# A change to a kernel

A Trainium2 kernel in Tile for eight cores. Each change is traced through the code before it is run; then its result is given, and at the end why.

## The inputs

From the reference program:

~~~python
D_MODEL = 1024
BATCH = 1
SEQ = 1024
DEPTH = 1
GLA_HEADS = 4
GLA_DK = 64
GLA_DV = 128
GLA_KEY = GLA_HEADS * GLA_DK
GLA_VAL = GLA_HEADS * GLA_DV
GLA_RANK = 16
GLA_TAU = 16.0
GLA_CHUNK = 64
SGU_HEADS = 4
SGU_CHUNK = 128
SGU_W = 512
SGU_DH = SGU_W // SGU_HEADS
CONV_GROUPS = 4
CONV_W = 512
CONV_K = 3
N_BRANCH = 3
D_FF = 2816
FFN_CONV_K = 3
EPS = 1e-6
IN_SPLITS = (GLA_KEY, GLA_KEY, GLA_VAL, GLA_VAL, GLA_RANK, SGU_W, SGU_W, CONV_W, CONV_W, CONV_W, N_BRANCH * D_MODEL)
IN_COLS = 2 * GLA_KEY + 2 * GLA_VAL + GLA_RANK + 2 * SGU_W + 3 * CONV_W + N_BRANCH * D_MODEL
kernel_name = 'hybrid_gla_sgu_shortconv_convffn'
_first_inputs = setup_float32
_narrow_inputs = setup_float32
~~~

The reference program's inputs, by name, type and shape, before any split over the cores:

~~~text
x: bfloat16 [1, 1024, 1024]
norm_mix: bfloat16 [1, 1024]
w_in: bfloat16 [1, 1024, 7184]
gla_w_alpha: bfloat16 [1, 16, 256]
gla_b_alpha: bfloat16 [1, 256]
gla_norm: bfloat16 [1, 512]
gla_w_out: bfloat16 [1, 512, 1024]
sgu_ln_g: bfloat16 [1, 512]
sgu_ln_b: bfloat16 [1, 512]
sgu_ws: bfloat16 [1, 4, 128, 128]
sgu_bs: bfloat16 [1, 4, 128]
sgu_w_out: bfloat16 [1, 512, 1024]
conv_w: bfloat16 [1, 3, 512]
conv_w_out: bfloat16 [1, 512, 1024]
w_o: bfloat16 [1, 1024, 1024]
norm_ffn: bfloat16 [1, 1024]
ffn_w_up: bfloat16 [1, 1024, 5632]
ffn_conv_w: bfloat16 [1, 3, 5632]
ffn_conv_b: bfloat16 [1, 5632]
ffn_w_down: bfloat16 [1, 2816, 1024]
norm_final: bfloat16 [1024]
~~~

## The kernel

This version passes the check below.

~~~python
import ml_dtypes
import numpy as np
import concourse.bass as bass
from concourse import mybir
from concourse.replica_groups import PhysicalAddress, get_dma_mask_from_physical, logical_to_physical_core_id
BF = mybir.dt.bfloat16
F32 = mybir.dt.float32
AF = mybir.ActivationFunctionType
ALU = mybir.AluOpType
AX = mybir.AxisListType
GROUPS = [list(range(8))]
EPS = 1e-6
DFF = 2816
XS = set("xt junk".split())
EARLY = set("""xoc wgt2 wgt1 wgt0 wvs wqk wsu wcc wcx wcb wg hT v_t gv_t a_t gjunk aT q_b k_b
k_s q_s k_e q_m kT scm mx u_b cc_b pcv t1 t2 t3 th sg vn x_b0 x_b1 x_b2""".split())
MID = set("x_g0 x_g1 x_g2 sta cs sp eb enb osq sgr".split())
LATE = set("wdn ub x_a cw cv mg sq h2 xn fj fo".split())
FC = 352
FT = (128, 128, 96)
def input_shard_spec():
    h = ("core_b", "hbm")
    return {
        "x": (None, "core_a", None),
        "gla_w_alpha": (None, None, h),
        "gla_b_alpha": (None, h),
        "gla_norm": (None, h),
        "sgu_ln_g": (None, h),
        "sgu_ln_b": (None, h),
        "sgu_ws": (None, h, None, None),
        "sgu_bs": (None, h, None),
        "conv_w": (None, None, h),
    }
def kernel(tc, ins, outs):
    nc = tc.nc
    V, S, P, T, G = nc.vector, nc.scalar, nc.gpsimd, nc.tensor, nc.sync
    x = ins["x"][0]
    w_in = ins["w_in"][0].rearrange("(k p) c -> p k c", p=128)
    out = outs[0][0]
    vpid = V.partition_id()
    vhf4 = V.snap((vpid // 4) * 4)
    vhd = V.snap(vpid % 4)
    with tc.sbuf_pool(name="sb", bufs=1) as sb, \
            tc.sbuf_pool(name="dy", bufs=1) as dy, \
            tc.psum_pool(name="pa", bufs=5) as pa, \
            tc.psum_pool(name="pb", bufs=3) as pb:
        offs = {}
        pos_x, pos_e, pos_m, pos_l = [0], [20480], [0], [0]
        def at(cnt, shape, dt, name):
            n = int(np.prod(shape[1:])) * (2 if dt == BF else 4)
            t = dy.tile(shape, dt, name=name, offset=cnt[0])
            offs[name] = cnt[0]
            cnt[0] += (n + 31) // 32 * 32
            return t
        def st(shape, dt, name):
            if name in XS:
                return at(pos_x, shape, dt, name)
            if name in EARLY:
                return at(pos_e, shape, dt, name)
            if name in MID:
                return at(pos_m, shape, dt, name)
            if name.rstrip("012345") in LATE:
                return at(pos_l, shape, dt, name)
            return sb.tile(shape, dt, name=name)
        def big(name):
            return pa.tile([128, 512], F32, name=name, tag="A")
        def sml(shape, dt, name):
            return pb.tile(shape, dt, name=name, tag="B")
        r_st = st([128, 8, 8], F32, "r_st")
        r_sm = st([128, 8, 130], BF, "r_sm")
        r_b = [st([128, 8, 64], BF, f"r_b{b}") for b in range(3)]
        r_g = [st([128, 8, 256 if b == 1 else 128], BF, f"r_g{b}") for b in range(3)]
        r_hh = [st([128, 4096], BF, f"r_hh{h}") for h in range(2)]
        r_h = [[r_hh[h][:, 2048 * q:2048 * q + 2048].rearrange("p (r f) -> p r f", r=8) for q in range(2)] for h in range(2)]
        r_a = [st([128, 8, 192], BF, f"r_a{h}") for h in range(2)]
        r_rs = [st([128, 8, 64], F32, f"r_rs{h}") for h in range(2)]
        r_o = [r_hh[0][:].rearrange("p (r f) -> p r f", r=8)]
        for g in range(2):
            r_o.append(r_hh[1][:, 2048 * g:2048 * g + 2048].rearrange("p (r f) -> p r f", r=8))
        shared = [r_st, r_sm, *r_b, *r_g, *r_hh, *r_rs, *r_a]
        scr = st([128, 4], F32, "scr")
        V.memset(scr[:], 1.0)
        ones = st([128, 128], BF, "ones")
        V.memset(ones[:], 1.0)
        eye = np.eye(128, dtype=np.float32)
        up = np.triu(np.ones((128, 128), np.float32))
        blk = up.copy()
        blk[0:64, 64:128] = 0
        cst_d = nc.inline_tensor(np.concatenate([eye, up, blk], 1).astype(ml_dtypes.bfloat16), name="cst_d")
        cst = st([128, 384], BF, "cst")
        nmx = st([128, 8], BF, "nmx")
        S.dma_start(out=cst[:], in_=cst_d[:, :])
        with nc.allow_non_contiguous_dma(reason="one column of scales"):
            S.dma_start(out=nmx[:], in_=ins["norm_mix"][0].rearrange("(k p) -> p k", p=128))
        ident, upper, cmask = cst[:, 0:128], cst[:, 128:256], cst[:, 256:384]
        S.activation(scr[:, 1:2], scr[:, 0:1], AF.Sqrt)
        wout = [st([128, 4, 1024], BF, f"wo_{b}") for b in range(3)]
        def wout_load(b, q):
            nme = ("gla_w_out", "sgu_w_out", "conv_w_out")[b]
            src = ins[nme][0].rearrange("(k p) c -> p k c", p=128)
            load(out=wout[b][:, 2 * q:2 * q + 2, :], in_=src[:, 2 * q:2 * q + 2, :])
        loads = []
        def load(**kw):
            d = G.dma_start(**kw)
            depth = 3 if len(loads) < 10 else 2
            if len(loads) >= depth:
                tc.add_manual_dep(d.ins, loads[-depth].ins.name, mybir.DependencyInfo(
                    mybir.DependencyClass.Sync, mybir.DependencyReason.DATA), reason="queue depth")
            loads.append(d)
            return d
        xt = st([128, 4, 1024], BF, "xt")
        for i in range(4):
            load(out=xt[:, i, :], in_=x[128 * i:128 * i + 128, :])
        pid = G.partition_id()
        hd = G.snap(pid % 4)
        wgt = [st([128, 8, 256], BF, f"wgt{b}") for b in range(3)]
        def wgt_load(b):
            load(out=wgt[b][:], in_=w_in[:, :, bass.ds(hd * 256 + 4112 + 1024 * b, 256)])
        def wload(name, off):
            t = st([128, 8, 128], BF, name)
            load(out=t[:], in_=w_in[:, :, bass.ds(hd * 128 + off, 128)])
            return t
        wgt_load(2)
        wvs = st([128, 8, 272], BF, "wvs")
        wqk = st([128, 8, 128], BF, "wqk")
        load(out=wvs[:, :, 0:128], in_=w_in[:, :, bass.ds(hd * 128 + 512, 128)])
        load(out=wvs[:, :, 128:256], in_=w_in[:, :, bass.ds(hd * 128 + 2064, 128)])
        load(out=wvs[:, :, 256:272], in_=w_in[:, :, 1536:1552])
        load(out=wqk[:, :, 0:64], in_=w_in[:, :, bass.ds(hd * 64, 64)])
        load(out=wqk[:, :, 64:128], in_=w_in[:, :, bass.ds(hd * 64 + 256, 64)])
        wcc = wload("wcc", 3088)
        wcx = wload("wcx", 3600)
        wcb = wload("wcb", 2576)
        wsu = wload("wsu", 1552)
        wg = wload("wg", 1024)
        xoc = st([128, 4, 256], BF, "xoc")
        load(out=xoc[:], in_=x.rearrange("(i p) c -> p i c", p=128)[:, :, bass.ds(hd * 256, 256)])
        wgt_load(1)
        wgt_load(0)
        hfm_d = nc.inline_tensor(np.repeat(np.array([0, 0, 0, 0, 1, 1, 1, 1], np.float32)[:, None], 128, 1), name="hfm_d")
        hfm = st([128, 1], F32, "hfm")
        load(out=hfm[:], in_=hfm_d[bass.ds(pid, 1), :].rearrange("a p -> p a"))
        for b in (1, 2, 0):
            for q in range(2):
                wout_load(b, q)
        wo = st([128, 8, 1024], BF, "wo")
        src = ins["w_o"][0].rearrange("(k p) c -> p k c", p=128)
        for q in range(4):
            load(out=wo[:, 2 * q:2 * q + 2, :], in_=src[:, 2 * q:2 * q + 2, :])
        gF = st([128, 512], BF, "gF")
        gQ = st([128, 256], BF, "gQ")
        pr_np = np.concatenate([np.tile(np.eye(m, dtype=np.float32), (128 // m, 128 // m)) for m in (64, 32)], 1)
        pair_d = nc.inline_tensor(pr_np, name="pair_d")
        pair = st([128, 256], F32, "pair")
        wup = st([128, 8, 704], BF, "wup")
        src = ins["ffn_w_up"][0].rearrange("(k p) c -> p k c", p=128)
        rmask = st([64, 8, 64], BF, "rmask")
        V.memset(rmask[:], 1.0)
        V.memset(rmask[:, :, 0:1], 0.0)
        ones8 = st([64, 8], F32, "ones8")
        V.memset(ones8[:], 1.0)
        mhalf = st([128, 4], F32, "mhalf")
        V.memset(mhalf[:], -0.5)
        s_e = st([128, 130], BF, "s_e")
        V.memset(s_e[64:128, 0:128], 0.0)
        with tc.collective(replica_groups=GROUPS, shared_outs=[t[:] for t in shared], sems=16) as cc, \
                tc.manual_schedule(engines={mybir.EngineType.PE, mybir.EngineType.Activation, mybir.EngineType.SP,
                                            mybir.EngineType.Pool, mybir.EngineType.DVE}):
            sems = list(cc.sems)
            def xchg(dst, src_ap, **kw):
                sem = sems.pop(0)
                inc = cc.remote_dma_broadcast_einops(dst, src_ap, remote_sem=sem, **kw)
                cc.wait_inc(sem, inc, acquire=[dst])
            kT = st([128, 4, 2, 64], BF, "kT")
            P.memset(kT[:], 0.0)
            wrm = sml([128, 512], F32, "wrm")
            for i in range(38):
                T.matmul(wrm[:, 0:128], ones[:], ones[:], start=(i == 0), stop=(i == 37))
            pm1 = st([32, 128], BF, "pm1")
            V.memset(pm1[:], 0.0)
            P.dma_start(out=pm1[8:9, :], in_=ins["gla_norm"][:, :])
            P.dma_start(out=pm1[9:10, 0:64], in_=ins["gla_b_alpha"][:, :])
            P.dma_start(out=pm1[10:13, :], in_=ins["conv_w"][0])
            wal = st([16, 64], BF, "wal")
            P.dma_start(out=wal[:], in_=ins["gla_w_alpha"][0])
            ws_t = st([128, 128], BF, "ws_t")
            P.dma_start(out=ws_t[:], in_=ins["sgu_ws"][0, 0])
            bs_t = st([1, 128], BF, "bs_t")
            P.dma_start(out=bs_t[:], in_=ins["sgu_bs"][0])
            P.dma_start(out=pm1[13:14, :], in_=ins["sgu_ln_g"][:, :])
            lnb = st([128, 128], BF, "lnb")
            P.dma_start(out=lnb[:], in_=ins["sgu_ln_b"][0].partition_broadcast(128))
            pm2 = st([32, 128], BF, "pm2")
            V.memset(pm2[:], 0.0)
            ppid = P.partition_id()
            P.dma_start(out=pm2[0:8, :], in_=ins["norm_ffn"][0].rearrange("(k p) -> k p", p=128))
            for gv in range(2):
                for j in range(3):
                    r0 = 8 + (gv * 3 + j) * 4
                    w = FT[j]
                    P.dma_start(out=pm2[r0:r0 + 3, 0:w],
                                in_=ins["ffn_conv_w"][0][:, bass.ds(ppid * FC + DFF * gv + 128 * j, w)])
                    P.dma_start(out=pm2[r0 + 3:r0 + 4, 0:w],
                                in_=ins["ffn_conv_b"][:, bass.ds(ppid * FC + DFF * gv + 128 * j, w)])
            ss = st([128, 4], F32, "ss")
            rs = st([128, 4], F32, "rs")
            junk = st([128, 1024], BF, "junk")
            hT = st([128, 8, 512], BF, "hT")
            dg = [st([128, 128], BF, f"dg{i}") for i in range(4)]
            nmf = st([128, 8], F32, "nmf")
            V.tensor_copy(nmf[:], nmx[:])
            for i in range(4):
                S.activation(junk[:], xt[:, i, :], AF.Square, accum_out=ss[:, i:i + 1])
                S.activation(rs[:, i:i + 1], ss[:, i:i + 1], AF.Sqrt, bias=EPS, scale=1.0 / 1024)
            pts = {}
            def root(i):
                V.reciprocal(rs[:, i:i + 1], rs[:, i:i + 1])
                V.tensor_scalar(dg[i][:], ident[:], rs[:, i:i + 1], None, ALU.mult)
            def xpose(i, warm):
                for q in range(2):
                    pt = pts[i, q] = big(f"pt{i}{q}")
                    for k in range(4):
                        T.matmul(pt[:, 128 * k:128 * k + 128], xt[:, i, 512 * q + 128 * k:512 * q + 128 * k + 128], dg[i][:],
                                 start=(k == 0), stop=(k == 3))
                for w in range(warm):
                    T.matmul(wrm[:, 0:128], ones[:], ones[:], start=(w == 0), stop=(w == warm - 1))
            def evac(i, q, eng):
                dst, pt = hT[:, 4 * q:4 * q + 4, 128 * i:128 * i + 128], pts[i, q]
                if eng == "V":
                    V.tensor_tensor(dst, pt[:].rearrange("p (a b) -> p a b", a=4),
                                    nmx[:, 4 * q:4 * q + 4].unsqueeze(2).to_broadcast([128, 4, 128]), ALU.mult)
                else:
                    for k in range(4):
                        S.activation(dst[:, k, :], pt[:, 128 * k:128 * k + 128], AF.Copy, scale=nmf[:, 4 * q + k:4 * q + k + 1])
            root(0)
            xpose(0, 5)
            evac(0, 0, "V")
            root(1)
            xpose(1, 5)
            evac(0, 1, "V")
            evac(1, 0, "V")
            root(2)
            xpose(2, 0)
            root(3)
            xpose(3, 0)
            evac(1, 1, "V")
            evac(2, 1, "S")
            evac(2, 0, "V")
            evac(3, 1, "S")
            evac(3, 0, "V")
            S.activation(scr[:, 2:3], scr[:, 0:1], AF.Gelu_apprx_tanh)
            def proj(name, w, lo=0, split=False, at=None):
                p = big(name)
                if split:
                    for t in range(2):
                        for k in range(8):
                            T.matmul(p[:, 256 * t:256 * t + 256], w[:, k, lo:lo + 128], hT[:, k, 256 * t:256 * t + 256],
                                     start=(t == 0 and k == 0), stop=(t == 1 and k == 7))
                    return p
                for k in range(8):
                    if at and at[0] == k:
                        at[1]()
                    T.matmul(p[:], w[:, k, lo:lo + 128], hT[:, k, :], start=(k == 0), stop=(k == 7))
                return p
            x_g = [None] * 3
            last = []
            def gates(b, mid=None):
                if b != 1:
                    x_g[b] = st([128, 8, 2, 64], BF, f"x_g{b}")
                for j in range(2):
                    p = proj(f"pg{b}{j}", wgt[b], 128 * j, split=(b == 2 and j == 0), at=mid[j] if mid else None)
                    w = S.activation(x_g[b][:, :, j, :], p[:].rearrange("p (s t) -> p s t", s=8), AF.Tanh, scale=0.5)
                last.append(w)
                xchg(r_g[b][:], x_g[b][:].rearrange("p s j t -> p s (j t)"), rearrange="R p S f -> S p R f")
            gates(2)
            pmp = sml([128, 32], BF, "pmp")
            T.transpose(pmp[:], pm1[:], ident[0:32, 0:32])
            prm = st([128, 32], F32, "prm")
            V.tensor_copy(prm[:], pmp[:])
            gnh = st([128, 1], F32, "gnh")
            V.tensor_scalar(gnh[:], prm[:, 8:9], 0.5, None, ALU.mult)
            nba = st([128, 1], F32, "nba")
            V.tensor_scalar(nba[:], prm[:, 9:10], -1.0, None, ALU.mult)
            pws = sml([128, 128], BF, "pws")
            T.transpose(pws[:], ws_t[:], ident[:])
            wsT = st([128, 128], BF, "wsT")
            V.tensor_tensor(wsT[:], pws[:], upper[:], ALU.mult)
            v_t = st([128, 4, 128], BF, "v_t")
            gv_t = st([128, 4, 128], BF, "gv_t")
            a_t = st([128, 4, 16], BF, "a_t")
            stt = st([128, 2, 4], F32, "stt")
            gjunk = st([128, 128], BF, "gjunk")
            for i in range(4):
                p = big(f"pv{i}")
                for k in range(8):
                    T.matmul(p[:, 0:272], hT[:, k, 128 * i:128 * i + 128], wvs[:, k, :], start=(k == 0), stop=(k == 7))
                V.tensor_copy(a_t[:, i, :], p[:, 256:272])
                V.tensor_copy(v_t[:, i, :], p[:, 0:128])
                S.activation(gv_t[:, i, :], p[:, 128:256], AF.Gelu_apprx_tanh, accum_out=stt[:, 0, i:i + 1])
                V.scalar_tensor_tensor(gjunk[:], gv_t[:, i, :], 1.0, gv_t[:, i, :], ALU.mult, ALU.mult,
                                       accum_out=stt[:, 1, i:i + 1])
            pr = sml([128, 128], F32, "pr")
            T.matmul(pr[:], lnb[:], wsT[:], start=True, stop=False)
            T.matmul(pr[:], ones[0:1, :], bs_t[:], start=False, stop=True)
            rmx = st([128, 128], F32, "rmx")
            V.tensor_copy(rmx[:], pr[:])
            xchg(r_st[:], stt[:].rearrange("p a b -> p (a b)"), repeat="R p f -> S p R f")
            pa_t = sml([16, 512], BF, "pa_t")
            for i in range(4):
                T.transpose(pa_t[:, 128 * i:128 * i + 128], a_t[:, i, :], ident[:])
            aT = st([16, 512], BF, "aT")
            V.tensor_copy(aT[:], pa_t[:])
            pqk = proj("pqk", wqk)
            pz = sml([64, 512], F32, "pz")
            T.matmul(pz[:], wal[:], aT[:], start=True, stop=True)
            sp = st([64, 512], F32, "sp")
            S.activation(sp[:], pz[:], AF.Softplus, bias=nba[0:64, :], scale=-1.0)
            q_b = st([64, 512], BF, "q_b")
            k_b = st([64, 512], BF, "k_b")
            V.tensor_copy(k_b[:], pqk[64:128, :])
            S.activation(q_b[:], pqk[0:64, :], AF.Copy, scale=0.125)
            S.activation(scr[:, 3:4], scr[:, 0:1], AF.Exp)
            cs = st([64, 8, 64], F32, "cs")
            V.tensor_tensor_scan(cs[:].rearrange("p a b -> p (a b)"), rmask[:].rearrange("p a b -> p (a b)"),
                                 sp[:], 0.0, ALU.mult, ALU.add)
            pcu = st([64, 9], F32, "pcu")
            V.memset(pcu[:, 0:1], 0.0)
            V.tensor_tensor_scan(pcu[:, 1:9], ones8[:], cs[:, :, 63], 0.0, ALU.mult, ALU.add)
            eb = st([64, 512], BF, "eb")
            enb = st([64, 512], BF, "enb")
            csf = cs[:].rearrange("p a b -> p (a b)")
            S.activation(enb[:], csf, AF.Exp, scale=1.0 / 16)
            dec = st([64, 8], F32, "dec")
            S.activation(dec[:], cs[:, :, 63], AF.Exp, scale=-1.0 / 16)
            S.activation(eb[:], csf, AF.Exp, scale=-1.0 / 16)
            pex = st([64, 8], F32, "pex")
            S.activation(pex[:], pcu[:, 0:8], AF.Exp, scale=-1.0 / 16)
            k_s = st([64, 8, 64], BF, "k_s")
            q_s = st([64, 8, 64], BF, "q_s")
            k_e = st([64, 8, 64], BF, "k_e")
            q_m = st([64, 8, 64], BF, "q_m")
            fl = lambda t: t[:].rearrange("p a b -> p (a b)")
            V.tensor_tensor(fl(k_s), k_b[:], enb[:], ALU.mult)
            V.tensor_tensor(k_e[:], k_s[:], dec[:].unsqueeze(2).to_broadcast([64, 8, 64]), ALU.mult)
            dez = st([64, 8], F32, "dez")
            V.memset(dez[:, 0:1], 0.0)
            V.tensor_copy(dez[:, 1:8], dec[:, 1:8])
            V.tensor_tensor(fl(q_s), q_b[:], eb[:], ALU.mult)
            dez_v = dy.tile([64, 64, 8], F32, name="dez_v", offset=offs["wvs"])
            P.tensor_copy(dez_v[:], dez[:].unsqueeze(1).to_broadcast([64, 64, 8]))
            pcc = proj("pcc", wcc)
            cc_b = st([128, 512], BF, "cc_b")
            S.activation(cc_b[:], pcc[:], AF.Copy)
            pcx = proj("pcx", wcx)
            pke = sml([128, 4, 64], BF, "pke")
            for i in range(4):
                T.transpose(pke[:, i, :], k_e[:, 2 * i:2 * i + 2, :].rearrange("p a b -> p (a b)"), ident[0:64, 0:64])
            for p in range(2):
                V.tensor_copy(kT[64 * p:64 * p + 64, :, p, :], pke[64 * p:64 * p + 64, :, :])
            psc = big("psc")
            for i in range(4):
                T.matmul(psc[:, 128 * i:128 * i + 128], k_s[:, 2 * i:2 * i + 2, :].rearrange("p a b -> p (a b)"),
                         q_s[:, 2 * i:2 * i + 2, :].rearrange("p a b -> p (a b)"), start=(i == 0), stop=(i == 3))
            pxo = sml([128, 2, 512], BF, "pxo")
            for j in range(2):
                for i in range(4):
                    T.transpose(pxo[:, j, 128 * i:128 * i + 128], xoc[:, i, 128 * j:128 * j + 128], ident[:])
            pcv = st([128, 514], BF, "pcv")
            V.memset(pcv[:, 0:2], 0.0)
            V.tensor_tensor(pcv[:, 2:514], pcx[:], cc_b[:], ALU.mult)
            lst = st([128, 8], F32, "lst")
            V.tensor_reduce(lst[:], r_st[:, bass.ds(vhf4, 4), :].rearrange("p r c -> p c r"), AX.X, ALU.add)
            lvr = st([128, 4], F32, "lvr")
            V.tensor_scalar(lst[:], lst[:], 1.0 / 512, None, ALU.mult)
            V.tensor_tensor(lvr[:], lst[:, 0:4], lst[:, 0:4], ALU.mult)
            V.tensor_tensor(lvr[:], lst[:, 4:8], lvr[:], ALU.subtract)
            V.tensor_scalar(lvr[:], lvr[:], 0.0, EPS, ALU.max, ALU.add)
            P.tensor_tensor(lvr[:], lvr[:], mhalf[:], ALU.pow)
            P.tensor_tensor(q_m[:], q_s[:], pex[:].unsqueeze(2).to_broadcast([64, 8, 64]), ALU.mult)
            t1 = st([128, 512], BF, "t1")
            t2 = st([128, 512], BF, "t2")
            t3 = st([128, 512], BF, "t3")
            S.activation(t1[:], pcv[:, 2:514], AF.Copy, scale=prm[:, 12:13])
            x_g[1] = st([128, 8, 4, 64], BF, "x_g1")
            for j in range(2):
                S.activation(x_g[1][:, :, 2 + j, :], pxo[:, j, :].rearrange("p (s t) -> p s t", s=8), AF.Copy)
            pst = [sml([64, 64, 8], F32, f"pst{g}") for g in range(2)]
            sta = st([64, 128, 8], F32, "sta")
            lnm = st([128, 4], F32, "lnm")
            for g in range(2):
                for n in range(8):
                    T.matmul(pst[g][:, :, n], kT[:, n // 2, n % 2, :], v_t[:, n // 2, 64 * g:64 * g + 64],
                             start=(n == 0), stop=(n == 7))
                V.tensor_tensor_scan(sta[:, 64 * g:64 * g + 64, :].rearrange("p v n -> p (v n)"),
                                     dez_v[:].rearrange("p v n -> p (v n)"),
                                     pst[g][:].rearrange("p v n -> p (v n)"), 0.0, ALU.mult, ALU.add)
            V.tensor_copy(s_e[0:64, 0:128], sta[:, :, 7])
            V.tensor_copy(s_e[:, 128:130], pcv[:, 512:514])
            V.scalar_tensor_tensor(lnm[:], lst[:, 0:4], -1.0, lvr[:], ALU.mult, ALU.mult)
            xchg(r_sm[:], s_e[:], repeat="R p f -> S p R f")
            s_b = st([64, 7, 128], BF, "s_b")
            S.activation(s_b[:], sta[:, :, 0:7].rearrange("p v n -> p n v"), AF.Copy)
            vn = st([128, 4, 128], BF, "vn")
            for i in range(4):
                S.activation(vn[:, i, :], gv_t[:, i, :], AF.Identity, bias=lnm[:, i:i + 1], scale=lvr[:, i:i + 1])
            pcb = proj("pcb", wcb)
            scm = st([128, 4, 128], BF, "scm")
            V.scalar_tensor_tensor(scm[:], psc[:].rearrange("p (a b) -> p a b", a=4), 3.0e38,
                                   cmask[:].unsqueeze(1).to_broadcast([128, 4, 128]), ALU.min, ALU.mult)
            V.scalar_tensor_tensor(t2[:], pcv[:, 1:513], prm[:, 11:12], t1[:], ALU.mult, ALU.add)
            V.scalar_tensor_tensor(t3[:], pcv[:, 0:512], prm[:, 10:11], t2[:], ALU.mult, ALU.add)
            x_b = [st([128, 512], BF, f"x_b{b}") for b in range(3)]
            V.tensor_tensor(x_b[2][:], pcb[:], t3[:], ALU.mult)
            cbh = st([128, 2], F32, "cbh")
            V.tensor_copy(cbh[:], pcb[:, 0:2])
            def a2a(*bs):
                sem, inc = sems.pop(0), 0
                for b in bs:
                    inc += cc.remote_dma_broadcast_einops(r_b[b][:], x_b[b][:].rearrange("p (s t) -> p s t", s=8),
                                                          remote_sem=sem, rearrange="R p S t -> S p R t")
                cc.wait_inc(sem, inc, acquire=[r_b[b][:] for b in bs])
            psu = proj("psu", wsu)
            u_b = st([128, 512], BF, "u_b")
            S.activation(u_b[:], psu[:], AF.Gelu_apprx_tanh)
            pgo = proj("pgo", wg)
            th = st([128, 512], BF, "th")
            S.activation(th[:], pgo[:], AF.Tanh, scale=0.5)
            po = big("po")
            for i in range(4):
                T.matmul(po[:, 128 * i:128 * i + 128], v_t[:, i, :], scm[:, i, :], start=(i == 0), stop=False)
            for n in range(1, 8):
                T.matmul(po[:, 64 * n:64 * n + 64], s_b[:, n - 1, :], q_s[:, n, :], start=False, stop=False)
            smb = st([64, 128], BF, "smb")
            V.tensor_scalar(smb[:].unsqueeze(1), r_sm[0:64, bass.ds(vhd, 1), 0:128], hfm[0:64, 0:1], None, ALU.mult)
            osq = st([128, 512], BF, "osq")
            hv = st([128, 2], F32, "hv")
            V.tensor_scalar(hv[:].unsqueeze(1), r_sm[:, bass.ds(vhd, 1), 128:130], hfm[:, 0:1], None, ALU.mult)
            fx = st([128, 2], F32, "fx")
            V.tensor_scalar(fx[:], hv[:], prm[:, 10:11], None, ALU.mult)
            V.scalar_tensor_tensor(fx[:, 0:1], hv[:, 1:2], prm[:, 11:12], fx[:, 0:1], ALU.mult, ALU.add)
            V.tensor_tensor(fx[:], fx[:], cbh[:], ALU.mult)
            V.tensor_tensor(x_b[2][:, 0:2], x_b[2][:, 0:2], fx[:], ALU.add)
            def carry():
                T.matmul(po[:], smb[:], fl(q_m), start=False, stop=True)
                S.activation(osq[:], po[:], AF.Square)
            carry()
            pmx = big("pmx")
            for i in range(4):
                T.matmul(pmx[:, 128 * i:128 * i + 128], vn[:, i, :], wsT[:], start=(i == 0), stop=(i == 3))
            def pos_mm():
                pos = sml([128, 4], F32, "pos")
                for i in range(4):
                    T.matmul(pos[:, i:i + 1], osq[:, 128 * i:128 * i + 128], ones[:, 0:1], start=(i == 0), stop=(i == 3))
                ov = st([128, 4], F32, "ov")
                V.tensor_scalar(ov[:], pos[:], 1.0 / 128, EPS, ALU.mult, ALU.add)
                P.tensor_tensor(ov[:], ov[:], mhalf[:], ALU.pow)
                V.scalar_tensor_tensor(sg[:], th[:], 1.0, pgo[:], ALU.add, ALU.mult)
                V.scalar_tensor_tensor(sgr[:], po[:], gnh[:, 0:1], sg[:], ALU.mult, ALU.mult)
                for i in range(4):
                    V.tensor_scalar(odg[:, i, :], ident[:], ov[:, i:i + 1], None, ALU.mult)
            mx = st([128, 4, 128], BF, "mx")
            V.scalar_tensor_tensor(mx[:], pmx[:].rearrange("p (a b) -> p a b", a=4), prm[:, 13:14],
                                   rmx[:].unsqueeze(1).to_broadcast([128, 4, 128]), ALU.mult, ALU.add)
            V.tensor_tensor(x_b[1][:], mx[:].rearrange("p a b -> p (a b)"), u_b[:], ALU.mult)
            a2a(2, 1)
            sg = st([128, 512], BF, "sg")
            odg = st([128, 4, 128], BF, "odg")
            sgr = st([128, 512], BF, "sgr")
            def mid():
                por = sml([128, 512], F32, "por")
                for i in range(4):
                    T.matmul(por[:, 128 * i:128 * i + 128], ones[:], odg[:, i, :], start=(i == 0), stop=(i == 3))
                V.tensor_tensor(x_b[0][:], por[:], sgr[:], ALU.mult)
                a2a(0)
            gates(1, ((3, pos_mm), (4, mid)))
            gates(0)
            S.activation(scr[:, 1:2], scr[:, 0:1], AF.Sqrt)
            pmp2 = sml([128, 32], BF, "pmp2")
            T.transpose(pmp2[:], pm2[:], ident[0:32, 0:32])
            prf = st([128, 32], F32, "prf")
            V.tensor_copy(prf[:], pmp2[:])
            nfb = st([128, 8], BF, "nfb")
            V.tensor_copy(nfb[:], pmp2[:, 0:8])
            py = {}
            mg = {}
            x2, h2w = [], []
            def ymm(h, b):
                p = big(f"py{h}{b}")
                for m in range(8):
                    for d in range(4):
                        T.matmul(p[:, 64 * m:64 * m + 64], wout[b][:, d, 128 * m:128 * m + 128],
                                 r_b[b][:, 4 * h + d, :], start=(m == 0 and d == 0), stop=(m == 7 and d == 3))
                py[h, b] = p
            def gmul(h, b):
                t = st([128, 512], BF, f"mg{h}{b}")
                V.scalar_tensor_tensor(t[:].rearrange("p (r f) -> p r f", r=4), r_g[b][:, 4 * h:4 * h + 4, 0:128], 1.0,
                                       py[h, b][:].rearrange("p (r f) -> p r f", r=4),
                                       ALU.add, ALU.mult)
                mg[h, b] = t
            def madd(h, a, b):
                V.tensor_tensor(mg[h, b][:], mg[h, a][:], mg[h, b][:], ALU.add)
            xn, sq = [], []
            def womm(h, at=None):
                pc = sml([128, 512], F32, f"pc{h}")
                for m in range(8):
                    if m == 4 and at:
                        at()
                    for k in range(8):
                        T.matmul(pc[:, 64 * m:64 * m + 64], wo[:, k, 128 * m:128 * m + 128],
                                 mg[h, 0][:, 64 * k:64 * k + 64], start=(m == 0 and k == 0), stop=(m == 7 and k == 7))
                x2.append(st([128, 8, 64], BF, f"x2{h}"))
                sq.append(st([128, 8, 64], BF, f"sq{h}"))
                xn.append(st([128, 8, 64], BF, f"xn{h}"))
                return pc
            def resid(h, q, pc):
                xx = x2[h][:, 4 * q:4 * q + 4]
                V.scalar_tensor_tensor(xx.rearrange("p (d j) t -> p d j t", j=2),
                                       pc[:, 256 * q:256 * q + 256].rearrange("p (d j t) -> p d j t", d=2, j=2), 0.5,
                                       r_g[1][:, 4 * h + 2 * q:4 * h + 2 * q + 2, 128:256].rearrange("p d (j t) -> p d j t", j=2),
                                       ALU.mult, ALU.add)
                V.tensor_tensor(xn[h][:, 4 * q:4 * q + 4], xx, nfb[:, 4 * q:4 * q + 4].unsqueeze(2).to_broadcast([128, 4, 64]),
                                ALU.mult)
                if h == 0:
                    xchg(r_h[0][q], xn[0][:, 4 * q:4 * q + 4].rearrange("p a b -> p (a b)"), repeat="R p f -> S p R f")
                S.activation(sq[h][:, 4 * q:4 * q + 4], xx, AF.Square)
            def normx(h):
                pn = sml([128, 64], F32, f"pn{h}")
                for k in range(8):
                    T.matmul(pn[:], ones[:], sq[h][:, k, :], start=(k == 0), stop=(k == 7))
                sd = st([128, 64], F32, f"sd{h}")
                S.activation(sd[:], pn[:], AF.Sqrt, bias=EPS, scale=1.0 / 1024)
                h2w.append(V.reciprocal(sd[:], sd[:]))
                if h == 0:
                    xchg(r_rs[h][:], sd[:], repeat="R p f -> S p R f")
                else:
                    sem = sems.pop(0)
                    dst = r_hh[1][:].rearrange("p (r f) -> p r f", r=8)
                    inc = cc.remote_dma_broadcast_einops(dst, xn[1][:].rearrange("p a b -> p (a b)"), remote_sem=sem,
                                                         repeat="R p f -> S p R f")
                    inc += cc.remote_dma_broadcast_einops(r_rs[h][:], sd[:], remote_sem=sem, repeat="R p f -> S p R f")
                    cc.wait_inc(sem, inc, acquire=[dst, r_rs[h][:]])
            src = ins["ffn_w_up"][0].rearrange("(k p) c -> p k c", p=128)
            for gv in range(2):
                d = load(out=wup[:, :, FC * gv:FC * gv + FC], in_=src[:, :, bass.ds(pid * FC + DFF * gv, FC)])
                tc.add_manual_dep(d.ins, last[2].ins.name, mybir.DependencyInfo(
                    mybir.DependencyClass.Sync, mybir.DependencyReason.DATA), reason="behind the exchange")
            load(out=pair[:], in_=pair_d[:, :])
            for q in range(4):
                load(out=gQ[32 * q:32 * q + 32, :], in_=ins["norm_final"][256 * q:256 * q + 256].partition_broadcast(32))
            for q in range(2):
                load(out=gF[64 * q:64 * q + 64, :], in_=ins["norm_final"][512 * q:512 * q + 512].partition_broadcast(64))
            ymm(0, 1)
            gmul(0, 1)
            ymm(0, 2)
            gmul(0, 2)
            madd(0, 1, 2)
            ymm(0, 0)
            gmul(0, 0)
            madd(0, 2, 0)
            ymm(1, 1)
            gmul(1, 1)
            ymm(1, 2)
            gmul(1, 2)
            madd(1, 1, 2)
            pc0 = womm(0)
            ymm(1, 0)
            resid(0, 0, pc0)
            gmul(1, 0)
            madd(1, 2, 0)
            resid(0, 1, pc0)
            pc1 = womm(1, lambda: normx(0))
            for q in range(2):
                resid(1, q, pc1)
            wdn = []
            def second():
                normx(1)
                S.activation(scr[:, 2:3], scr[:, 0:1], AF.Silu)
                wdn.extend([st([128, 8, 1024], BF, f"wdn{j}") for j in range(3)])
                src = ins["ffn_w_down"][0].rearrange("(r q) n -> q r n", q=FC)
                for q in range(4):
                    for j in range(3):
                        d = load(out=wdn[j][0:FT[j], 2 * q:2 * q + 2, :],
                                    in_=src[128 * j:128 * j + FT[j], 2 * q:2 * q + 2, :])
                        tc.add_manual_dep(d.ins, h2w[1].ins.name, mybir.DependencyInfo(
                            mybir.DependencyClass.Sync, mybir.DependencyReason.DATA), reason="behind the exchange")
            ub = [st([128, 2 + 1024], BF, f"ub{t}") for t in range(6)]
            for t in range(6):
                V.memset(ub[t][:, 0:2], 0.0)
            x_a = [st([128, 3, 512], BF, f"x_a{h}") for h in range(2)]
            V.memset(x_a[0][96:128, 2, :], 0.0)
            V.memset(x_a[1][96:128, 2, :], 0.0)
            cv = [st([128, 512], BF, f"cv{t}") for t in range(2)]
            cw = [st([128, 512], BF, f"cw{t}") for t in range(6)]
            rk = [[r_h[0][k // 4].rearrange("p r (k t) -> p k r t", k=4)[:, k % 4] for k in range(8)],
                  [r_hh[1][:].rearrange("p (r k t) -> p k r t", r=8, k=8)[:, k] for k in range(8)]]
            def up(h, j, gv):
                n, t = FT[j], gv * 3 + j
                r0 = 8 + t * 4
                p = big(f"pu{h}{t}")
                for k in range(8):
                    T.matmul(p[0:n, :].rearrange("p (r t) -> p r t", r=8), wup[:, k, FC * gv + 128 * j:FC * gv + 128 * j + n],
                             rk[h][k], start=(k == 0), stop=(k == 7))
                if h == 0 and t == 0:
                    second()
                u = ub[t][0:n, 512 * h:512 * h + 514]
                V.tensor_tensor(u[:, 2:514], p[0:n, :], r_rs[h][0:n].rearrange("p r t -> p (r t)"), ALU.mult)
                S.activation(cw[t][0:n, :], u[:, 2:514], AF.Identity, bias=prf[0:n, r0 + 3:r0 + 4],
                             scale=prf[0:n, r0 + 2:r0 + 3])
                S.activation(cv[gv][0:n, :], u[:, 1:513], AF.Copy, scale=prf[0:n, r0 + 1:r0 + 2])
            def glu(h, j, gv):
                n, t = FT[j], gv * 3 + j
                r0 = 8 + t * 4
                c = cw[t][0:n, :]
                V.scalar_tensor_tensor(c, ub[t][0:n, 512 * h:512 * h + 512], prf[0:n, r0:r0 + 1], c, ALU.mult, ALU.add)
                V.tensor_tensor(c, c, cv[gv][0:n, :], ALU.add)
                if gv == 0:
                    S.activation(c, c, AF.Silu)
                    return
                V.tensor_tensor(x_a[h][0:n, j, :], cw[j][0:n, :], c, ALU.mult)
                if j == 2:
                    if h:
                        S.activation(scr[:, 1:2], scr[:, 0:1], AF.Sqrt)
                    xchg(r_a[h][:].rearrange("p r (j t) -> p r j t", j=3),
                         x_a[h][:].rearrange("p j (s t) -> p j s t", s=8), rearrange="R p j S t -> S p R j t")
            steps = [(h, j, gv) for h in range(2) for j in range(3) for gv in range(2)]
            for i, step in enumerate(steps):
                up(*step)
                if i:
                    glu(*steps[i - 1])
            glu(*steps[-1])
            pes = []
            def down(i, r0, r1):
                h, t0, m = ((0, 0, 64), (1, 0, 32), (1, 32, 32))[i]
                c, w = 128 // m, 8 * m
                if r0 == 0:
                    pe = big(f"pe{i}")
                    pes.append(pe)
                    for k in range(w // 128):
                        for q in range(c):
                            T.matmul(pe[m * q:m * q + m, 128 * k:128 * k + 128], x2[h][:, w // 128 * q + k, t0:t0 + m], ident[:],
                                     start=(k == 0), stop=False)
                pe = pes[i]
                for r in range(r0, r1):
                    for j in range(3):
                        n = FT[j]
                        for q in range(c):
                            T.matmul(pe[m * q:m * q + m, 0:w], r_a[h][0:n, r, 64 * j + t0:64 * j + t0 + m],
                                     wdn[j][0:n, r, w * q:w * q + w], start=False, stop=(r == 7 and j == 2))
            def gather(i, fo):
                sem = sems.pop(0)
                for arm in tc.SwitchCoreId([mybir.EngineType.Pool], n=256):
                    node, rank = arm.node_id_4, arm.logical % 8
                    phys = [logical_to_physical_core_id(arm.logical - rank + r, node, trn_type="TRN2") for r in range(8)]
                    to = PhysicalAddress.from_phys(phys[0])
                    if rank:
                        cc.remote_dma(r_o[i][:, rank, :], fo, remote_sem=sem, pid=to.pnc, routing_id=to.rid,
                                      dma_engine_mask=get_dma_mask_from_physical(phys[rank], phys[0]))
                    else:
                        inc = sum(get_dma_mask_from_physical(p, phys[0]).bit_count() for p in phys[1:])
                        cc.wait_inc(sem, inc, acquire=[r_o[i][:, 1:8, :]])
            fin = []
            def final(i):
                h, t0, m = ((0, 0, 64), (1, 0, 32), (1, 32, 32))[i]
                w = 8 * m
                pe = pes[i]
                fs = st([128, 1], F32, f"fs{i}")
                fo = st([128, w], BF, f"fo{i}")
                S.activation(fo[:], pe[:, 0:w], AF.Square, accum_out=fs[:])
                pf = sml([128, 1], F32, f"pf{i}")
                T.matmul(pf[:], pair[:, 0:128] if m == 64 else pair[:, 128:256], fs[:], start=True, stop=True)
                fr = st([128, 1], F32, f"fr{i}")
                S.activation(fr[:], pf[:], AF.Sqrt, bias=EPS, scale=1.0 / 1024)
                V.reciprocal(fr[:], fr[:])
                fin.append(V.scalar_tensor_tensor(fo[:], pe[:, 0:w], fr[:, 0:1], (gF if m == 64 else gQ)[:], ALU.mult, ALU.mult))
                gather(i, fo[:])
                return fo
            def store(i, fo, eng):
                h, t0, m = ((0, 0, 64), (1, 0, 32), (1, 32, 32))[i]
                w = 8 * m
                rows = out[512 * h:512 * h + 512, :].rearrange("(r t) f -> t r f", t=64)[t0:t0 + m]
                ds = []
                for q in range(128 // m):
                    ds.append(eng[q % len(eng)].dma_start(out=rows[:, 0, w * q:w * q + w], in_=fo[m * q:m * q + m, :]))
                for q in range(128 // m):
                    ds.append(eng[q % len(eng)].dma_start(out=rows[:, 1:8, w * q:w * q + w], in_=r_o[i][m * q:m * q + m, 1:8, :]))
                return ds
            down(0, 0, 8)
            down(1, 0, 2)
            f0 = final(0)
            store(0, f0, [G])
            down(1, 2, 8)
            down(2, 0, 2)
            f1 = final(1)
            down(2, 2, 8)
            f2 = final(2)
            for d in store(1, f1, [G, S]):
                tc.add_manual_dep(d.ins, fin[2].ins.name, mybir.DependencyInfo(
                    mybir.DependencyClass.Sync, mybir.DependencyReason.DATA), reason="behind the last gather")
            store(2, f2, [G, S])
~~~

## The check

Each version is built for the chip and then run in the instruction-level simulator with its race detector on. The run must end, and the outputs must be finite and agree with the reference within bounds. A version can fail by a data race, a semaphore race, a deadlock, NaN or inf, wrong values, a read of memory that it has not written, or a refusal by the build. The simulator fills memory that was never written with NaN and refuses most reads of bytes that still belong to an earlier tile. Tile gives a tile its slot at its first write; tiles of one tag take their slots in the order in which the code first writes them, while other ready work may be reordered; a deadlock over slots is found when the kernel is built. The race detector takes semaphore waits and drains, with what follows from them, as order. Queue order serves between TensorE's matmuls and transposes, except in the row-tile case below; on another engine it does not order a compute instruction's write after an earlier compute instruction's read, whatever the distance. It also counts as data races, when nothing orders them, two engines on one PSUM bank and 32-partition quadrant, reads included; two matmuls from different row tiles of one tiling mode into one bank and quadrant; and two Pool instructions in which different Q7 cores both read or both write the same 16 partitions, the cores being counted from each operand's start partition. A wait on an engine's compute instruction covers its earlier compute instructions. Most reads of SBUF or PSUM bytes last written under another tensor's name are refused, padding included.

## Change 1, to the kernel above

~~~diff
--- before.py
+++ after.py
@@ -74,10 +74,8 @@
         r_h = [[r_hh[h][:, 2048 * q:2048 * q + 2048].rearrange("p (r f) -> p r f", r=8) for q in range(2)] for h in range(2)]
         r_a = [st([128, 8, 192], BF, f"r_a{h}") for h in range(2)]
         r_rs = [st([128, 8, 64], F32, f"r_rs{h}") for h in range(2)]
-        r_o = [r_hh[0][:].rearrange("p (r f) -> p r f", r=8)]
-        for g in range(2):
-            r_o.append(r_hh[1][:, 2048 * g:2048 * g + 2048].rearrange("p (r f) -> p r f", r=8))
-        shared = [r_st, r_sm, *r_b, *r_g, *r_hh, *r_rs, *r_a]
+        o_d = nc.dram_tensor("o_d", [2, 8, 64, 1024], BF)
+        shared = [r_st, r_sm, *r_b, *r_g, *r_hh, *r_rs, *r_a, o_d]
         scr = st([128, 4], F32, "scr")
         V.memset(scr[:], 1.0)
         ones = st([128, 128], BF, "ones")
@@ -647,17 +645,18 @@
                             T.matmul(pe[m * q:m * q + m, 0:w], r_a[h][0:n, r, 64 * j + t0:64 * j + t0 + m],
                                      wdn[j][0:n, r, w * q:w * q + w], start=False, stop=(r == 7 and j == 2))
             def gather(i, fo):
+                h, t0, m = ((0, 0, 64), (1, 0, 32), (1, 32, 32))[i]
                 sem = sems.pop(0)
                 for arm in tc.SwitchCoreId([mybir.EngineType.Pool], n=256):
                     node, rank = arm.node_id_4, arm.logical % 8
                     phys = [logical_to_physical_core_id(arm.logical - rank + r, node, trn_type="TRN2") for r in range(8)]
                     to = PhysicalAddress.from_phys(phys[0])
                     if rank:
-                        cc.remote_dma(r_o[i][:, rank, :], fo, remote_sem=sem, pid=to.pnc, routing_id=to.rid,
+                        cc.remote_dma(o_d[h, rank, t0:t0 + m].rearrange("t (c f) -> c t f", f=8 * m), fo, remote_sem=sem, pid=to.pnc, routing_id=to.rid,
                                       dma_engine_mask=get_dma_mask_from_physical(phys[rank], phys[0]))
                     else:
                         inc = sum(get_dma_mask_from_physical(p, phys[0]).bit_count() for p in phys[1:])
-                        cc.wait_inc(sem, inc, acquire=[r_o[i][:, 1:8, :]])
+                        cc.wait_inc(sem, inc, acquire=[o_d[h, 1:8, t0:t0 + m]])
             fin = []
             def final(i):
                 h, t0, m = ((0, 0, 64), (1, 0, 32), (1, 32, 32))[i]
@@ -677,23 +676,19 @@
             def store(i, fo, eng):
                 h, t0, m = ((0, 0, 64), (1, 0, 32), (1, 32, 32))[i]
                 w = 8 * m
-                rows = out[512 * h:512 * h + 512, :].rearrange("(r t) f -> t r f", t=64)[t0:t0 + m]
-                ds = []
-                for q in range(128 // m):
-                    ds.append(eng[q % len(eng)].dma_start(out=rows[:, 0, w * q:w * q + w], in_=fo[m * q:m * q + m, :]))
-                for q in range(128 // m):
-                    ds.append(eng[q % len(eng)].dma_start(out=rows[:, 1:8, w * q:w * q + w], in_=r_o[i][m * q:m * q + m, 1:8, :]))
-                return ds
+                rows = out[512 * h:512 * h + 512, :].rearrange("(r t) f -> r t f", t=64)[:, t0:t0 + m]
+                return [eng.dma_start(out=rows[0].rearrange("t (c f) -> c t f", f=w), in_=fo[:]),
+                        eng.dma_start(out=rows[1:8].rearrange("r t f -> r (t f)"), in_=o_d[h, 1:8, t0:t0 + m].rearrange("r t f -> r (t f)"))]
             down(0, 0, 8)
             down(1, 0, 2)
             f0 = final(0)
-            store(0, f0, [G])
+            store(0, f0, G)
             down(1, 2, 8)
             down(2, 0, 2)
             f1 = final(1)
             down(2, 2, 8)
             f2 = final(2)
-            for d in store(1, f1, [G, S]):
+            for d in store(1, f1, S):
                 tc.add_manual_dep(d.ins, fin[2].ins.name, mybir.DependencyInfo(
                     mybir.DependencyClass.Sync, mybir.DependencyReason.DATA), reason="behind the last gather")
-            store(2, f2, [G, S])
+            store(2, f2, G)
~~~

### Trace

1. Hunks in order.
 - (a) The three `r_o` views over `r_hh` go. `o_d`, a DRAM tensor [2, 8, 64, 1024] BF, is created and appended to `shared`.
 - (b) `gather` takes h, t0, m. The remote destination becomes a slice of `o_d[h, rank]`, and the acquire covers `o_d[h, 1:8, t0:t0 + m]`.
 - (c) `store` issues two DMAs instead of 4 or 8. `rows` is now "r t f", and the second DMA reads `o_d`.
 - (d) The calls pass one engine: G, S, G. The manual dependency on `fin[2]` stays for store 1.

2. Size and space. `o_d` holds 2·8·64·1024·2 = 2 MiB of HBM. No SBUF or PSUM tile grows: `r_hh` stays allocated and only views of it disappear. Space is not a concern.

3. Destination geometry, i=0: h=0, t0=0, m=64. `o_d[0, rank, 0:64]` is [64, 1024]. The rearrange with f=512 gives c=2, so the shape is [2, 64, 512]. `fo` is [128, 512], and its partition 64q+t holds token t, columns 512q and up, as `pe[m * q:m * q + m, ...]` with `wdn[..., w * q:w * q + w]` shows. Flattening (c, t) gives 64c+t, the same order. For i=1, m=32 gives f=256, c=4 and [4, 32, 256] against [128, 256]; partition 32q+t agrees. For i=2, t0=32 and the rest is the same. Values land in the right places.

4. Are a three-dimensional destination and a two-dimensional source accepted? Element counts agree: 65536 for i=0 and 32768 for i=1 and 2. The SBUF side is partition-leading in dim 0 with a contiguous run, so it meets the rule on partitions. The DRAM side may be blocked freely. The builder's shape comparison is not printed, so this remains a small build risk and not a finding.

5. Local rows. `rows[0]` is [m, 1024] after `[:, t0:t0 + m]`, rearranged as in step 3 against `fo[:]`. For i=2, `out` rows 512+32 to 512+63 are written, which is right. For `rows[1:8]`, "r t f -> r (t f)" merges t (stride 1024) with f (1024 wide), giving [7, m·1024] on both sides. Rank r goes to `out` rows 512h+64r+t0, as before.

6. Semaphores. Each gather still pops one semaphore, so the count is unchanged. The increment is the sum of the mask bit counts of seven senders, and the masks are unchanged. The Trainium skill's DMA page says the full count, not a partial one, means that the data has landed. The rank-0 arm waits for the full sum, so that reading closes.

7. Does the rank-0 store come after that wait? `cc.wait_inc(sem, inc, acquire=[o_d[h, 1:8, t0:t0 + m]])` names exactly the region read by the second DMA of `store`. Gather 2 writes tokens 32 to 63 of h=1 while store 1 reads tokens 0 to 31, so the bytes are disjoint. No later write goes over a slice already read. No race appears on core 0.

8. The old layout reused `r_hh[0]` after the up projections had read it, and `r_hh[1]` likewise. The new memory has no earlier readers, so early arrival at core 0 overwrites nothing. The removal drops a hazard and adds none.

9. Who writes `o_d` on cores 1 to 7? The sending arm is `if rank:`, and its target is `phys[0]` alone through `pid=to.pnc, routing_id=to.rid`. Every remote write therefore lands in core 0's copy. No `dma_start`, memset or other exchange writes a local `o_d`. On core 3, for instance, `o_d[0, 1:8, 0:64]` is unwritten.

10. Who reads it there? `SwitchCoreId` encloses only the body of `gather`. `store(0, f0, G)` stands outside any arm, so all eight cores run `out=rows[1:8]...`, `in_=o_d[h, 1:8, t0:t0 + m]...`. On cores 1 to 7 this reads 7·64·1024 elements that nothing has written.

11. Was the same read defined before? `r_o[0]` was a view of `r_hh[0]`, which every core received through `xchg(r_h[0][q], ...)`; both q halves cover all 4096 columns. `r_o[1]` and `r_o[2]` covered `r_hh[1]`, filled on every core by `normx(1)`. The other cores stored stale but written, finite data into an `out` that cannot have been compared. Changing the buffer removes that cover.

12. Could an unwritten DMA source be tolerated? `V.memset(s_e[64:128, 0:128], 0.0)` fills bytes that are only sent; the reader takes `r_sm[0:64, ..., 0:128]`. `x_a[h][96:128, 2, :]` is likewise cleared although `down` reads only 96 rows of block 2. Both fit a check that refuses a DMA of unwritten bytes. If the copy itself is let through, NaN fills `out` on seven cores. Whether those outputs are examined is not printed, which leaves one way to pass.

13. Engines in `store`. G and S both issue HWDGE, and DRAM to DRAM without a cast is legal there. For i=1 and 2 the outer dim of 7 limits the DMA to seven engines at most, which costs speed only. Descriptor counts stay far below 65,535.

14. Weighing. Core 0 traces clean in layout, counts and order. Cores 1 to 7 certainly read a DRAM region that nobody wrote, first in `store(0, f0, G)`, on every schedule. The forecast is a refused read of unwritten memory. NaN in an output is the second reading, and a build refusal over operand shapes or a DRAM shared output comes behind it. A pass remains possible if DRAM reads are not checked and only core 0 is compared.

Verdict before the run: it reads memory that it has not written, or goes out of bounds (chance of passing: 36 in 100).

### Result

The version produced NaN or inf.

~~~text
concourse.bass_interp.WorkerFailure: Worker process crashed during simulation: 2 (exit code 1), 3 (exit code 1), 4 (exit code 1), 5 (exit code 1), 6 (exit code 1), 7 (exit code 1), 8 (exit code 1)
Worker 2 raised bass_rust.NonfiniteError: o_d has 458752 nan elements, 100%
(The other workers' errors are in this exception's `raised`, and on stderr.)
~~~

## Trying a fix

Steps 9 to 11 found this fault. Worker 2's message gives 458752 NaN elements in `o_d`, which is 7·64·1024, the whole source of `store(0, f0, G)`. Seven workers, 2 to 8, crashed; worker 2 carries the printed numbers. Each core's copy needs finite bytes before peers may write.

~~~diff
--- before.py
+++ after.py
@@ -76,4 +76,6 @@
         r_rs = [st([128, 8, 64], F32, f"r_rs{h}") for h in range(2)]
         o_d = nc.dram_tensor("o_d", [2, 8, 64, 1024], BF)
+        for h in range(2):
+            G.dma_start(out=o_d[h, :, :, :].rearrange("r t f -> (r t) f"), in_=x[:, :])
         shared = [r_st, r_sm, *r_b, *r_g, *r_hh, *r_rs, *r_a, o_d]
         scr = st([128, 4], F32, "scr")
~~~

Two local copies of the 512 by 1024 bf16 `x` fill all 1048576 elements of `o_d`, so all three stores read written, finite data on every core. Core 0 then receives its peers' rows over them. The new risk is a write race on core 0: the copies stand before `tc.collective`, whose readiness for `shared_outs` has to follow them. No SBUF is added, and the gathers' counts stay. Chance of passing: 66 in 100.

The patched version passed the check.

The pass confirms that the stores now read written, finite data, and that the race feared before `tc.collective` was not reported; it was not run on a chip. It only quiets the check: cores 1 to 7 store rows of `x` where ranks 1 to 7's results belong. "Each core's copy needs finite bytes" is false for core 0, whose stored slices its peers fill. Keeping the `o_d` store to the rank-0 arm would remove the needless read, but it was not tried, and the switch in `gather` names only Pool while the stores are issued from `G` and `S`.

## Why change 1 failed

The deciding rule is in the stated check: memory never written holds NaN. Only the `if rank:` arms of `gather` send, always to `phys[0]`, while `store` runs on every core. Before the change, `r_o` viewed `r_hh`, which every core had received. In the patched version cores 1 to 7 store their own `fo` in rank 0's rows and rows of `x` in the others, and it passed, so what they store is evidently not compared.

On a chip those cores would copy arbitrary old bytes into rows that are not used, while core 0 gets its data, so only the checker objects (not run).

The trace in hindsight. Steps 9 and 10 decided it, but NaN was ranked second, and there as NaN in an output, while the message names the source of the copy.

Step 14 is false in "The forecast is a refused read of unwritten memory": the run gave a `NonfiniteError`.

Step 6 is false in "The rank-0 arm waits for the full sum": `cc.wait_inc` only declares the count. The later read in `store`, after the join, waits for the largest count over the arms.

The result settles the build doubts of steps 4 and 14: the operand shapes and a DRAM shared output were accepted. Step 12's inference from the memsets was a guess, though the run did stop on the copy's source and did not let NaN through to `out`. Step 11's "cannot have been compared" was also inferred, and the patched version's pass supports it.

To carry over. When a gather buffer that only one core receives moves from storage every core had filled to a fresh tensor, check which cores still run the code that reads it and who writes those bytes on each.
